# A change to a kernel

A Trainium2 kernel in raw Bass. Each change is traced through the code before it is run; then its result is given, and at the end why.

## The inputs

From the reference program:

~~~python
D_MODEL = 1024
BATCH = 1
SEQ = 256
DEPTH = 2
HEAD_DIM = 64
MLA_HEADS = 8
MLA_Q_RANK = 192
MLA_KV_RANK = 128
MLA_NOPE = 64
MLA_ROPE = 32
MLA_V = 64
ROPE_THETA = 10000.0
FOX_HEADS = 8
DSA_HEADS = 8
IDX_HEADS = 8
IDX_DIM = 32
DSA_MAX_TOPK = 256
N_BRANCH = 3
BRANCH_WIDTH = MLA_HEADS * MLA_V
D_FF = 2816
CONV_WIDTH = 3
Q_BLOCK = 128
LN_EPS = 1e-5
RMS_EPS = 1e-6
DEEPNORM_ALPHA = (2 * DEPTH) ** 0.25
DEEPNORM_BETA = (8 * DEPTH) ** -0.25
SPLIT_SIZES = (
    MLA_Q_RANK, MLA_KV_RANK, MLA_ROPE,
    FOX_HEADS * HEAD_DIM, FOX_HEADS * HEAD_DIM, FOX_HEADS * HEAD_DIM, FOX_HEADS,
    DSA_HEADS * HEAD_DIM, HEAD_DIM, HEAD_DIM,
    IDX_HEADS * IDX_DIM, IDX_DIM, IDX_HEADS,
    N_BRANCH * D_MODEL,
)
D_IN = sum(SPLIT_SIZES)
kernel_name = 'hybrid_mla_fox_dsa_deepnorm'
_drawn_inputs = setup_inputs
def setup_inputs(seed: int = 0) -> dict:
    key = jax.random.key(seed)
    ks = jax.random.split(key, 20)
    f32 = jnp.float32
    nrm = lambda k, shape, scale: jax.random.normal(k, shape, f32) * scale
    x = nrm(ks[0], (BATCH, SEQ, D_MODEL), 1.0)
    start = jax.random.randint(ks[1], (BATCH, 1), 0, 1024, dtype=jnp.int32)
    positions = start + jnp.arange(SEQ, dtype=jnp.int32)[None, :]
    w_in = nrm(ks[2], (DEPTH, D_MODEL, D_IN), D_MODEL ** -0.5)
    b_gate = nrm(ks[3], (DEPTH, N_BRANCH, D_MODEL), 0.02)
    b_forget = 1.0 + 3.0 * jax.random.uniform(ks[4], (DEPTH, FOX_HEADS), f32)
    mla_q_norm = 1.0 + nrm(ks[5], (DEPTH, MLA_Q_RANK), 0.02)
    mla_kv_norm = 1.0 + nrm(ks[6], (DEPTH, MLA_KV_RANK), 0.02)
    mla_w_uq = nrm(ks[7], (DEPTH, MLA_Q_RANK, MLA_HEADS * (MLA_NOPE + MLA_ROPE)), MLA_Q_RANK ** -0.5)
    mla_w_ukv = nrm(ks[8], (DEPTH, MLA_KV_RANK, MLA_HEADS * (MLA_NOPE + MLA_V)), MLA_KV_RANK ** -0.5)
    w_branch = nrm(ks[9], (DEPTH, N_BRANCH, BRANCH_WIDTH, D_MODEL), DEEPNORM_BETA * BRANCH_WIDTH ** -0.5)
    w_out = nrm(ks[10], (DEPTH, D_MODEL, D_MODEL), DEEPNORM_BETA * D_MODEL ** -0.5)
    ln1_g = 1.0 + nrm(ks[11], (DEPTH, D_MODEL), 0.02)
    ln1_b = nrm(ks[12], (DEPTH, D_MODEL), 0.02)
    ffn_w_up = nrm(ks[13], (DEPTH, D_MODEL, 2 * D_FF), D_MODEL ** -0.5)
    ffn_conv_w = nrm(ks[14], (DEPTH, CONV_WIDTH, D_FF), CONV_WIDTH ** -0.5)
    ffn_conv_b = nrm(ks[15], (DEPTH, D_FF), 0.02)
    ffn_w_down = nrm(ks[16], (DEPTH, D_FF, D_MODEL), DEEPNORM_BETA * D_FF ** -0.5)
    ln2_g = 1.0 + nrm(ks[17], (DEPTH, D_MODEL), 0.02)
    ln2_b = nrm(ks[18], (DEPTH, D_MODEL), 0.02)
    return {'x': x, 'positions': positions, 'w_in': w_in, 'b_gate': b_gate, 'b_forget': b_forget,
            'mla_q_norm': mla_q_norm, 'mla_kv_norm': mla_kv_norm, 'mla_w_uq': mla_w_uq, 'mla_w_ukv': mla_w_ukv,
            'w_branch': w_branch, 'w_out': w_out, 'ln1_g': ln1_g, 'ln1_b': ln1_b,
            'ffn_w_up': ffn_w_up, 'ffn_conv_w': ffn_conv_w, 'ffn_conv_b': ffn_conv_b, 'ffn_w_down': ffn_w_down,
            'ln2_g': ln2_g, 'ln2_b': ln2_b}
def setup_inputs(seed=0):
    import zlib
    import numpy as np
    out = dict(_drawn_inputs(seed))
    spreads = {}
    factors = {'b_gate': 8.0, 'mla_q_norm': 8.0, 'mla_kv_norm': 8.0, 'ffn_conv_b': 8.0}
    for name, (base, spread) in spreads.items():
        noise = np.random.default_rng([zlib.crc32(name.encode()), seed]).standard_normal(out[name].shape)
        drawn = base * np.exp(spread * noise) if base else spread * noise
        out[name] = __import__('jax').numpy.asarray(drawn.astype(out[name].dtype))
    for name, factor in factors.items():
        out[name] = (out[name] * factor).astype(out[name].dtype)
    return out
~~~

## The kernel

This version passes the check below. Parts that the changes do not touch are left out, as marked.

~~~python
from contextlib import ExitStack
import numpy as np
import concourse.bass as bass
from concourse import mybir
F32 = mybir.dt.float32
F32R = mybir.dt.float32r
BF16 = mybir.dt.bfloat16
I32 = mybir.dt.int32
ACT = mybir.ActivationFunctionType
ALU = mybir.AluOpType
AX = mybir.AxisListType
P = 128
T = 256
NT = T // P
DM = 1024
KD = DM // P
H = 8
NB = 3
HD = 64
ROPE = 32
HALF = ROPE // 2
QK = HD + ROPE
# ... lines 23 to 26 left out
FT = DFF // P
TOPK = T // 4
DEPTH = 2
ALPHA = float((2 * DEPTH) ** 0.25)
# ... lines 31 to 61 left out
ODD_NO = {s: i for i, s in enumerate(ODD_ORDER)}
N_ODD = len(ODD)
LAST_SLOT = SLOTS + LAG_V
B_GATE, B_S, B_PT, B_QK, B_ODD, B_O = (0, 1), 2, 3, 4, 5, (6, 7)
B_PROJ = [(0, 1, 4)[u % 3] for u in range(KD)] + [(2, 3, 0, 1, 4)[u % 5] for u in range((NB - 1) * KD)]
B_PROJ[-1] = B_ODD
B_R = ((2, 3), (0, 1))
B_X = ((4, 5), (6, 7))
B_LAT = (4, 5)
B_Z = ((0, 1), (2, 3), (0, 1), (2, 3), (0, 1), (6, 7))
B_KV = ((2, 3), (4, 5))
PER = dict(
    weights_hi=NP, weights_lo=NP, first_half_split=1, panel_used=NP,
    x_ready=4 * NT, x_turned=4 * NT, x_hi_ready=4 * NT, x_lo_ready=4 * NT,
    vectors_turned=1, vectors_ready=1, gate_bias_ready=1,
    z_product=NZ, z_even_ready=NZ, z_odd_ready=NZ,
    latent_squares=1, latent_rms=1, latents_normed=1, latents_turned=1, latents_scaled=1, latents_hi=1, latents_lo=1,
    mla_q_product=1, mla_q_ready=NT, rotations_ready=1, rotated=1, mla_kv_product=3, mla_kv_even_ready=2, mla_kv_odd_ready=2,
    forget_logits_ready=1, forget_logs_ready=1, log_forgets_ready=1, index_keys_copied=1, decay_operands_ready=1,
    gate_product=SLOTS // 2, gate_ready=SLOTS, head_turned=SLOTS, head_ready=SLOTS,
# ... lines 82 to 88 stand in the diff
                  ln1_g, ln1_b, w_up, conv_w, conv_b, w_down, ln2_g, ln2_b, out):
    ctx = ExitStack()
    with ctx:
        def sb(name, shape, dt=F32):
            return ctx.enter_context(nc.sbuf_tensor(name, shape, dt))
        def sem(name):
            return ctx.enter_context(nc.semaphore(name))
        s_weights_hi = sem("weights_hi")
        s_weights_lo = sem("weights_lo")
        s_first_half_split = sem("first_half_split")
        s_panel_used = sem("panel_used")
        s_x_ready = sem("x_ready")
        s_x_turned = sem("x_turned")
        s_x_hi_ready = sem("x_hi_ready")
        s_x_lo_ready = sem("x_lo_ready")
        s_vectors_turned = sem("vectors_turned")
        s_vectors_ready = sem("vectors_ready")
        s_gate_bias_ready = sem("gate_bias_ready")
        s_z_product = sem("z_product")
        s_z_even_ready = sem("z_even_ready")
        s_z_odd_ready = sem("z_odd_ready")
        s_latent_squares = sem("latent_squares")
        s_latent_rms = sem("latent_rms")
        s_latents_normed = sem("latents_normed")
        s_latents_turned = sem("latents_turned")
# ... lines 114 to 141 left out
        s_outputs_lo_ready = sem("outputs_lo_ready")
        s_index_head_added = sem("index_head_added")
        s_index_masked = sem("index_masked")
        s_selection_ready = sem("selection_ready")
        s_proj_product = sem("proj_product")
        s_proj_gated = sem("proj_gated")
        s_merged_added = sem("merged_added")
        s_merged_hi_ready = sem("merged_hi_ready")
        s_merged_lo_ready = sem("merged_lo_ready")
# ... lines 151 to 156 stand in the diff
        s_hidden_ready = sem("hidden_ready")
        s_hidden_hi_ready = sem("hidden_hi_ready")
        s_hidden_lo_ready = sem("hidden_lo_ready")
        loaded = [ctx.enter_context(nc.semaphore(f"w_loaded{i}")) for i in range(RAW)]
        s_in = ctx.enter_context(nc.semaphore("inputs_loaded"))
        s_x_in = [ctx.enter_context(nc.semaphore(f"x_loaded{t}")) for t in range(NT)]
        s_vecs = ctx.enter_context(nc.semaphore("vectors_loaded"))
        s_gb = ctx.enter_context(nc.semaphore("norm_vectors_loaded"))
        s_const = ctx.enter_context(nc.semaphore("constants_ready"))
# ... lines 166 to 168 left out
        def at(name, l, count):
            return l * PER[name] + count + BEFORE.get(name, 0)
# ... lines 171 to 174 left out
        x_tok = sb("x_tok", [P, NT, DM])
# ... lines 176 to 190 left out
        eps = sb("eps", [P, 2])
# ... lines 192 to 195 left out
        V_CW, V_CB, V_BG = 0, 3 * FT, 4 * FT
# ... lines 197 to 252 left out
                negm = sh("negm", [P, 2, NT])
        with ExitStack() as ffn:
            sf = sized(ffn)
            ht_hi = sf("ht_hi", [P, FT, T], F32R)
            ht_lo = sf("ht_lo", [P, FT, T], F32R)
            cv = sf("cv", [P, 2, T])
            ge = sf("ge", [P, 2, T])
            hf = sf("hf", [P, 2, T])
            res = sf("res", [P, NT, DM])
            ln_g = sf("ln_g", [P, DM])
# ... lines 263 to 269 stand in the diff
            pos_col = ss_("pos_col", [P, NT], I32)
            pos_f = ss_("pos_f", [P, T])
            pos_c = ss_("pos_c", [P, NT])
            freq = ss_("freq", [P, HALF])
            turns = ss_("turns", [P, NT, HALF])
        SPAN = (slice(0, P), slice(P, 3 * P))
        HEAD_ROWS = (QK, HD + 2, HD)
        ROUND = 1.5 * 2 ** 23
        TWO_PI = (6.28125, 0.0019340515136718750, float(np.float32(2 * np.pi - 6.28125 - 0.0019340515136718750)))
        PI_BELOW = 3.1415925
# ... lines 280 to 290 left out
        def x_half(t, half):
            k = KD // 2
            return ((slice(None), slice(k * half, k * half + k), slice(P * t, P * t + P)),
                    ps[:, B_X[t][half], :].rearrange("p (k t) -> p k t", t=P))
# ... lines 295 to 344 left out
        def panel_extents(p):
            if any(p in at for at in Z_AT):
                return [(P, slice(0, 4 * ZC))]
            if p == UQ_AT:
                return [(P, slice(0, H * QK)), (QR - P, slice(H * QK, 2 * H * QK))]
            if p == UKV_AT:
                return [(P, slice(0, 1024))]
            if p >= DOWN_AT:
                return [(P, slice(0, 512 * DOWN_K[(p - DOWN_AT) % len(DOWN_K)]))]
            return [(P, slice(0, PANEL))]
        FIRST_COLS = [slice(0, 2 * ZC), slice(2 * ZC, 3 * ZC), slice(3 * ZC, 4 * ZC)]
        block = ctx.enter_context(nc.Block())
        @block.sync
        def _(sp):
            for t in range(NT):
                sp.dma_start(x_tok[:, t, :], x[0, P * t:P * t + P, :]).then_inc(s_x_in[t], 16)
            with sp.Fori(0, DEPTH) as l:
                for p in range(NP):
                    sp.wait_ge(s_weights_lo, at("weights_lo", l, p - RAW + 1))
                    for dst, src in halves(l, p):
                        sp.dma_start(dst, src).then_inc(loaded[p % RAW], 16)
            for t in range(NT):
                for half in range(2):
                    cols = slice(512 * half, 512 * half + 512)
                    sp.wait_ge(s_x_ready, DEPTH * PER["x_ready"] + 2 * t + half + 1)
                    sp.dma_start(out[0, P * t:P * t + P, cols], x_tok[:, t, cols]).then_inc(s_out, 16)
            sp.wait_ge(s_out, 16 * 2 * NT)
        @block.tensor
        def _(pe):
            def product(dst, a_hi, a_lo, b_hi, b_lo, first, last):
                pe.matmul(dst, a_hi, b_hi, start=first, stop=False)
                pe.matmul(dst, a_hi, b_lo, start=False, stop=False)
                return pe.matmul(dst, a_lo, b_hi, start=False, stop=last)
            def panel(l, p, k, ncol):
                pe.wait_ge(s_weights_lo, at("weights_lo", l, p + 1))
                return view(w_hi, p % 2, k, ncol), view(w_lo, p % 2, k, ncol)
            def by_token(l, p, k_of, nk, ncol, lhs, banks, first, last):
                whi, wlo = panel(l, p, nk, ncol)
                for t in range(NT):
                    tok = slice(P * t, P * t + P)
# ... lines 385 to 389 left out
            def last_two_panels(l, p, k_of, nk, lhs, first):
# ... lines 391 to 393 left out
                for t, i, k in steps:
                    if t == 0 and k == 0:
                        pe.wait_ge(s_weights_lo, at("weights_lo", l, p + i + 1))
                    tok = slice(P * t, P * t + P)
                    whi, wlo = view(w_hi, (p + i) % 2, nk[i], 512), view(w_lo, (p + i) % 2, nk[i], 512)
                    ins = product(ps[:, B_R[1][t], :], lhs[0][:, k_of[i] + k, tok], lhs[1][:, k_of[i] + k, tok],
                                  whi[:, k, :], wlo[:, k, :], first and i == 0 and k == 0, i == 1 and k == nk[i] - 1)
                    if k == nk[i] - 1 and t == 1:
                        ins.then_inc(s_panel_used, 1)
                    elif k == nk[i] - 1 and i == 1:
                        ins.then_inc(s_residual_product, 1)
            def turn_x(l, j):
                for t in range(NT):
                    for half in range(2):
                        pe.wait_ge(s_x_ready, at("x_ready", l, 4 * j + 2 * t + half + 1))
                        for k in range(KD // 2):
                            kk = KD // 2 * half + k
                            ins = pe.transpose(ps[:, B_X[t][half], P * k:P * k + P], x_tok[:, t, P * kk:P * kk + P],
                                               ident[:])
                        ins.then_inc(s_x_turned, 1)
            def z_panel(l, i, half):
                if half == 0 and 2 <= i <= 4:
                    pe.wait_ge(s_z_even_ready, at("z_even_ready", l, i - 1))
                    pe.wait_ge(s_z_odd_ready, at("z_odd_ready", l, i - 1))
                if half == 0 and i == 5:
                    pe.wait_ge(s_mla_q_ready, at("mla_q_ready", l, NT))
                p = Z_AT[i][half]
                for t, ins in by_token(l, p, 4 * half, 4, ZC, (xt_hi, xt_lo), B_Z[i], half == 0, half == 1):
                    if half == 1 and t == 0:
# ... lines 423 to 431 left out
            def mla_queries(l):
# ... lines 433 to 435 left out
                for t in range(NT):
                    tok = slice(P * t, P * t + P)
                    for c in range(2):
                        for half, (n, kk) in enumerate(((P, 0), (QR - P, 2))):
                            cols = slice(H * QK * half + 384 * c, H * QK * half + 384 * c + 384)
                            ins = product(ps[:, 4 + 2 * t + c, 0:384], c_hi[0:n, kk, tok], c_lo[0:n, kk, tok],
                                          w_hi[0:n, s, cols], w_lo[0:n, s, cols], half == 0, half == 1)
# ... lines 443 to 445 left out
            def mla_keys(l):
# ... lines 447 to 450 left out
                for c in range(2):
                    if c == 1:
                        pe.wait_ge(s_mla_q_ready, at("mla_q_ready", l, 1))
                    for t in range(NT):
                        tok = slice(P * t, P * t + P)
                        cols = slice(512 * c, 512 * c + 512)
                        ins = product(ps[:, B_KV[c][t], :], c_hi[:, 1, tok], c_lo[:, 1, tok],
                                      w_hi[:, p % 2, cols], w_lo[:, p % 2, cols], True, True)
# ... lines 459 to 461 left out
            def gate_tile(l, s):
# ... lines 463 to 471 left out
                cols = slice(P * (s % 2), P * (s % 2) + P)
                for k in range(KD):
                    ins = product(ps[:, B_GATE[s % 2], 0:T], whi[:, k, cols], wlo[:, k, cols],
# ... lines 475 to 569 left out
            def values(l, hh):
# ... lines 571 to 580 left out
                cols, buf = slice(HD * h, HD * h + HD), hh % 2
                pe.matmul(ps[:, B_O[0], cols], pts[:, buf, 0:P], v[0], start=True, stop=True)
                pe.matmul(ps[:, B_O[1], cols], pts[:, buf, P:T], v[0], start=True, stop=False)
                pe.matmul(ps[:, B_O[1], cols], pts[:, buf, T:3 * P], v[1], start=False, stop=True).then_inc(s_head_output, 1)
            def branch_panel(l, q, tiles=range(4)):
# ... lines 586 to 589 left out
                for jj in tiles:
# ... lines 591 to 603 left out
                    for k in range(4):
                        cols = slice(P * jj, P * jj + P)
                        ins = product(dst, whi[:, k, cols], wlo[:, k, cols], ot_hi[:, 4 * n + k, :],
# ... lines 607 to 611 left out
            def ffn_up(l, f, slot, first):
# ... lines 613 to 616 left out
                for i in range(2):
                    for k in range(KD):
                        cols = slice(P * i, P * i + P)
                        ins = product(ps[:, slot, T * i:T * i + T], whi[:, k, cols], wlo[:, k, cols],
# ... lines 621 to 623 left out
            with pe.Fori(0, DEPTH) as l:
                turn_x(l, 0)
                pe.wait_ge(s_x_lo_ready, at("x_lo_ready", l, 4))
# ... lines 627 to 674 left out
                pe.wait_ge(s_x_lo_ready, at("x_lo_ready", l, 8))
# ... lines 676 to 690 left out
        def _(act):
            def split_hi(l, p):
# ... lines 693 to 695 left out
                for n, cols in panel_extents(p):
                    ins = act.activation(w_hi[0:n, p % 2, cols], raw[0:n, p % RAW, cols], ACT.Copy)
                ins.then_inc(s_weights_hi, 1)
            def x_hi(l, j, t):
                for half in range(2):
                    act.wait_ge(s_x_turned, at("x_turned", l, 4 * j + 2 * t + half + 1))
                    dst, src = x_half(t, half)
                    act.activation(xt_hi[dst], src, ACT.Copy).then_inc(s_x_hi_ready, 1)
            def z_out(l, i):
                act.wait_ge(s_z_product, at("z_product", l, i + 1))
                act.activation(z1[:, 0, ZC * i:ZC * i + ZC], ps[:, B_Z[i][0], 0:ZC], ACT.Copy).then_inc(s_z_even_ready, 1)
            def gate(l, s):
# ... lines 708 to 711 left out
                act.activation(gates[:, s, :], ps[:, B_GATE[s % 2], 0:T], ACT.Tanh,
                                   scale=0.5, bias=bg2[:, s:s + 1]).then_inc(s_gate_ready, 1)
            def head_out(l, s):
# ... lines 715 to 719 left out
                if b < 2:
                    ins = act.activation(qks[0:d, s % 2, :, :], ps[0:d, B_QK, :].rearrange("p (a t) -> p a t", a=2),
                                         ACT.Copy)
                else:
                    ins = act.activation(qks[0:d, s % 2, 0, :], ps[0:d, B_QK, 0:T], ACT.Copy, scale=HD ** -0.5)
                ins.then_inc(s_head_ready, 1)
            def odd_out(l, s):
                what, n = ODD[s]
                act.wait_ge(s_odd_product, at("odd_product", l, ODD_NO[s] + 1))
                if what == "iq":
                    ins = act.activation(iqt[:], ps[:, B_ODD, :].rearrange("p (b t) -> p b t", b=2), ACT.Copy)
                elif what == "ik":
                    for j in range(4):
                        act.activation(ikt[:, j, :], ps[:, B_ODD, 0:T], ACT.Copy, scale=group[:, j:j + 1])
                    ins = act.activation(skt[:], ps[0:HD, B_ODD, T:2 * T], ACT.Copy)
                elif what == "cum":
                    cum = ps[:, B_ODD, 0:2 * H].rearrange("p (t h) -> p t h", t=NT)
                    act.wait_ge(s_decay_operands_ready, at("decay_operands_ready", l, 1))
                    act.activation(fq_aug[:, :, :, HD], cum, ACT.Copy)
                    ins = act.activation(fk_aug[:, :, :, HD + 1], cum, ACT.Copy, scale=-1.0)
# ... lines 740 to 743 left out
                else:
                    b, t = divmod(n, NT)
                    ins = act.activation(ot_hi[:, 4 * b:4 * b + 4, P * t:P * t + P],
                                         odd_psum(s).rearrange("p (k t) -> p k t", k=4), ACT.Copy)
                ins.then_inc(s_odd_job_read, 1)
            def softmax_exp(l, hh):
# ... lines 750 to 752 left out
                    act.wait_ge(s_probs_turned, at("probs_turned", l, hh - 1))
                for t in range(NT):
                    cols = SPAN[t]
                    src = ssc[:, cols] if b == 2 else ps[:, B_S, cols]
                    ins = act.activation(prob[:, hh % 2, cols], src, ACT.Exp, bias=negm[:, hh % 2, t:t + 1],
                                         accum_out=rsum[:, b, t, h:h + 1])
                ins.then_inc(s_probs_ready, 1)
            def merged_hi(l, j):
                act.wait_ge(s_merged_added, at("merged_added", l, (NB - 2) * KD + j + 1))
# ... lines 762 to 769 stand in the diff
                                   scale=column(vec_t, V_CW + 2 * FT, f)).then_inc(s_conv_first_tap, 1)
            def gelu(l, f, buf, first):
                act.wait_ge(s_conv_ready, at("conv_ready", l, f + 1))
                if not first:
                    act.wait_ge(s_hidden_ready, at("hidden_ready", l, f - 1))
                act.activation(ge[:, buf, :], cv[:, buf, :], ACT.Gelu, bias=column(vec_t, V_CB, f)).then_inc(s_gelu_ready, 1)
            def hidden_hi(l, f, buf):
                act.wait_ge(s_hidden_ready, at("hidden_ready", l, f + 1))
                act.activation(tile_at(ht_hi, f), hf[:, buf, :], ACT.Copy).then_inc(s_hidden_hi_ready, 1)
            def load_vectors(l):
# ... lines 780 to 785 left out
                    (vecs[V_QN + 1:V_QN + 2, 0:QR - P], q_norm[one, P:QR]),
                    (vecs[V_KN:V_END, :], kv_norm[one]),
                    (bfor[:], b_forget[one].rearrange("a h -> (a h)").partition_broadcast(P)),
                ):
                    act.dma_start(dst, src).then_inc(s_vecs, 16)
            def load_norm(l, g, b):
                one = bass.ds(l, 1)
                act.dma_start(ln_g[:], g[one].rearrange("a d -> (a d)").partition_broadcast(P)).then_inc(s_gb, 16)
                act.dma_start(ln_b[:], b[one].rearrange("a d -> (a d)").partition_broadcast(P)).then_inc(s_gb, 16)
            act.dma_start(pos_row[:], positions.partition_broadcast(P)).then_inc(s_in, 16)
            act.dma_start(pos_col[:], positions.rearrange("a (t p) -> p (a t)", p=P),
                          allow_slow_non_contiguous=True).then_inc(s_in, 16)
            act.wait_ge(s_setup, 1)
# ... lines 799 to 805 stand in the diff
                x_hi(l, 0, 1)
                load_vectors(l)
                for p in range(GATE_AT):
                    split_hi(l, p + 1)
                    if p == 0:
                        act.wait_ge(s_vectors_turned, at("vectors_turned", l, 1))
                        act.activation(vec_t[:], ps[:, 2, 0:P], ACT.Copy).then_inc(s_vectors_ready, 1)
                    if p in Z_LAST:
                        z_out(l, Z_LAST.index(p))
                    if p == 2:
                        act.wait_ge(s_latent_squares, at("latent_squares", l, 1))
                        act.activation(small[:, 4:6], small[:, 0:2], ACT.Sqrt, scale=1.0 / QR, bias=eps[:, 1:2])
                        act.activation(small[:, 6:8], small[:, 2:4], ACT.Sqrt, scale=1.0 / KVR,
                                           bias=eps[:, 1:2]).then_inc(s_latent_rms, 1)
                    if p == 4:
                        act.wait_ge(s_latents_scaled, at("latents_scaled", l, 1))
                        act.activation(c_hi[:, 0:2, :], c_f[:, 0:2, :], ACT.Copy)
                        act.activation(c_hi[0:QR - P, 2, :], c_f[0:QR - P, 2, :], ACT.Copy).then_inc(s_latents_hi, 1)
                    if p == UQ_AT:
# ... lines 825 to 827 left out
                        for t in range(NT):
# ... lines 829 to 832 left out
                            act.activation(q_tok[:, t, :].rearrange("p (c n) -> p c n", c=2),
                                               ps[:, 4 + 2 * t:6 + 2 * t, 0:384], ACT.Copy, scale=QK ** -0.5).then_inc(s_mla_q_ready, 1)
                    if p == UKV_AT:
                        for c in range(2):
                            act.wait_ge(s_mla_kv_product, at("mla_kv_product", l, 2 * c + 1))
                            kd, ks, vd, vs = keys_values(c, 0)
                            act.activation(kd, ks, ACT.Copy)
                            act.activation(vd, vs, ACT.Copy).then_inc(s_mla_kv_even_ready, 1)
                    if p == Z_AT[4][1] + 1:
# ... lines 842 to 844 left out
                        act.activation(fl[:], fe[:], ACT.Ln, bias=1.0).then_inc(s_forget_logs_ready, 1)
# ... lines 846 to 862 left out
                merged_hi(l, 1)
                split_hi(l, OUT_AT)
                merged_hi(l, 2)
                merged_hi(l, 3)
                for q in range(3):
                    split_hi(l, OUT_AT + q + 1)
                    if q == 0:
                        for j in range(KD // 2, KD):
                            merged_hi(l, j)
                    if q == 1:
# ... lines 873 to 882 stand in the diff
                        split_hi(l, UP_AT + f + 1)
                    if f >= 1:
                        gelu(l, f - 1, (f - 1) % 2, f < 3)
                    if f >= 2:
                        hidden_hi(l, f - 2, f % 2)
                    conv_first(l, f, f % 2)
                for p in range(DOWN_AT, NP):
                    if p < NP - 1:
                        split_hi(l, p + 1)
                    if p == DOWN_AT:
                        gelu(l, FT - 1, (FT - 1) % 2, False)
                        hidden_hi(l, FT - 2, FT % 2)
                        hidden_hi(l, FT - 1, (FT - 1) % 2)
# ... lines 896 to 901 stand in the diff
            def split_lo(l, p):
                dve.wait_ge(s_weights_hi, at("weights_hi", l, p + 1))
                for n, cols in panel_extents(p):
                    ins = dve.tensor_tensor(w_lo[0:n, p % 2, cols], raw[0:n, p % RAW, cols],
                                            w_hi[0:n, p % 2, cols].bitcast(F32), ALU.subtract)
                ins.then_inc(s_weights_lo, 1)
            def x_lo(l, j):
                for t in range(NT):
                    for half in range(2):
                        dve.wait_ge(s_x_hi_ready, at("x_hi_ready", l, 4 * j + 2 * t + half + 1))
                        dst, src = x_half(t, half)
                        dve.tensor_tensor(xt_lo[dst], src, xt_hi[dst].bitcast(F32), ALU.subtract)\
# ... lines 914 to 917 left out
            def rms_sums(l):
                dve.drain()
                dve.wait_ge(s_z_even_ready, at("z_even_ready", l, 1))
                for t in range(NT):
                    for i, (c, n) in enumerate(((C_CQ, QR), (C_CKV, KVR))):
                        z = z1[:, t, c:c + n]
                        ins = dve.tensor_tensor_reduce(cn[:, t, c:c + n], z, z, 1.0, 0.0, ALU.mult, ALU.add,
                                                       accum_out=small[:, 2 * i + t:2 * i + t + 1])
                ins.then_inc(s_latent_squares, 1)
            def rms_scale(l):
                dve.wait_ge(s_latent_rms, at("latent_rms", l, 1))
                dve.reciprocal(small[:, 8:12], small[:, 4:8])
                dve.drain()
                for t in range(NT):
                    for i, (c, n) in enumerate(((C_CQ, QR), (C_CKV, KVR))):
                        ins = dve.tensor_scalar(cn[:, t, c:c + n], z1[:, t, c:c + n],
                                                small[:, 8 + 2 * i + t:9 + 2 * i + t], None, ALU.mult)
                ins.then_inc(s_latents_normed, 1)
            def latent_gain(l):
                dve.wait_ge(s_latents_turned, at("latents_turned", l, 1))
                dve.tensor_scalar(c_f[:, 0, :], ps[:, B_LAT[0], 0:T], vec_t[:, V_QN:V_QN + 1], None, ALU.mult)
                dve.tensor_scalar(c_f[:, 1, :], ps[:, B_LAT[0], T:2 * T], vec_t[:, V_KN:V_KN + 1], None, ALU.mult)
                r = QR - P
                dve.tensor_scalar(c_f[0:r, 2, :], ps[0:r, B_LAT[1], 0:T], vec_t[0:r, V_QN + 1:V_QN + 2], None,
                                      ALU.mult).then_inc(s_latents_scaled, 1)
            def latent_lo(l):
                dve.wait_ge(s_latents_hi, at("latents_hi", l, 1))
                dve.tensor_tensor(c_lo[:, 0:2, :], c_f[:, 0:2, :], c_hi[:, 0:2, :].bitcast(F32), ALU.subtract)
                r = QR - P
                dve.tensor_tensor(c_lo[0:r, 2, :], c_f[0:r, 2, :], c_hi[0:r, 2, :].bitcast(F32),
                                      ALU.subtract).then_inc(s_latents_lo, 1)
            def rotate(first, second, c, s, tmp, out1, out2):
                for i, (a, b) in enumerate(((first, c), (second, s), (first, s), (second, c))):
                    dve.tensor_tensor(tmp[i], a, b, ALU.mult)
                dve.drain()
                dve.tensor_tensor(out1, tmp[0], tmp[1], ALU.subtract)
                return dve.tensor_tensor(out2, tmp[2], tmp[3], ALU.add)
# ... lines 955 to 966 left out
            def forget_logits(l):
                dve.drain()
                dve.wait_ge(s_z_even_ready, at("z_even_ready", l, 5))
                dve.tensor_tensor(fx[:], z1[:, :, C_FL:C_FL + H], bfor[:, None, :].broadcast_to([P, NT, H]), ALU.add)
                dve.drain()
                dve.scalar_tensor_tensor(fe[:], fx[:], -1.0, fx[:], ALU.mult, ALU.min).then_inc(s_forget_logits_ready, 1)
            def log_forget(l):
                dve.wait_ge(s_forget_logs_ready, at("forget_logs_ready", l, 1))
                dve.scalar_tensor_tensor(fx[:], fx[:], 0.0, fl[:], ALU.min, ALU.subtract).then_inc(s_log_forgets_ready, 1)
# ... lines 976 to 982 left out
            def index_scores(l, n):
# ... lines 984 to 988 left out
                for j, h in enumerate(hs):
                    w = z1[:, t, C_IW + h:C_IW + h + 1]
                    r = rel[:, n % 2, keys * j:keys * j + keys]
                    if h == 0:
                        ins = dve.tensor_scalar(ix[:, SPAN[t]], r, w, None, ALU.mult)
                    else:
                        if j:
                            dve.drain()
                        ins = dve.scalar_tensor_tensor(ix[:, SPAN[t]], r, w, ix[:, SPAN[t]], ALU.mult, ALU.add)
# ... lines 998 to 1003 left out
            def selection(l):
                dve.tensor_scalar(selm[:], ixw[:], (LOWEST + TAKEN) / 2, MASKED, ALU.is_gt, ALU.mult)
                dve.drain()
                dve.tensor_tensor(selm[:, 0:P], selm[:, 0:P], mask_b[:], ALU.add)
                dve.tensor_tensor(selm[:, T:3 * P], selm[:, T:3 * P], mask_b[:], ALU.add).then_inc(s_selection_ready, 1)
            def row_max(l, hh):
# ... lines 1010 to 1013 left out
                for t in range(NT):
                    src = ps[:, B_S, SPAN[t]]
                    if b == 2:
                        dve.scalar_tensor_tensor(ssc[:, SPAN[t]], dist[:, t, 0:P * (t + 1)], -(2.0 ** -(8 * (h + 1) / H)),
                                                 src, ALU.mult, ALU.add)
# ... lines 1019 to 1029 left out
            def normalise(l, b):
# ... lines 1031 to 1033 left out
                dve.reciprocal(rinv[:], rsum[:, b])
                dve.drain()
                for t in range(NT):
                    ins = dve.tensor_tensor(o_tok[:, t, :].rearrange("p (h n) -> p h n", h=H),
                                            ps[:, B_O[t], :].rearrange("p (h n) -> p h n", h=H),
                                            rinv[:, t, :][:, :, None].broadcast_to([P, H, HD]), ALU.mult)
                ins.then_inc(s_outputs_normed, 1)
            def turned_lo(l, s):
                b, t = divmod(ODD[s][1], NT)
                dve.wait_ge(s_odd_job_read, at("odd_job_read", l, ODD_NO[s] + 1))
                dst = (slice(None), slice(4 * b, 4 * b + 4), slice(P * t, P * t + P))
                dve.tensor_tensor(ot_lo[dst], odd_psum(s).rearrange("p (k t) -> p k t", k=4),
                                      ot_hi[dst].bitcast(F32), ALU.subtract).then_inc(s_outputs_lo_ready, 1)
            def merge(l, q, tiles=range(4)):
# ... lines 1048 to 1050 left out
                for jj in tiles:
# ... lines 1052 to 1059 left out
                    dve.scalar_tensor_tensor(dst, gates[:, u, :], 1.0, proj_psum(u), ALU.add, ALU.mult).then_inc(s_proj_gated, 1)
            def merged_lo(l, j):
                dve.wait_ge(s_merged_hi_ready, at("merged_hi_ready", l, j + 1))
                dve.scalar_tensor_tensor(mg_lo[:, j, :], merged[:, j, :], 0.5, mg_hi[:, j, :].bitcast(F32),
                                             ALU.mult, ALU.subtract).then_inc(s_merged_lo_ready, 1)
            def residual(l, j, c, t):
                cols = slice(512 * c, 512 * c + 512)
                dve.drain()
                if t == 0:
                    dve.wait_ge(s_residual_product, at("residual_product", l, 2 * j + c + 1))
# ... lines 1070 to 1072 left out
                dve.scalar_tensor_tensor(res[:, t, cols], x_tok[:, t, cols], ALPHA, ps[:, B_R[c][t], :],
                                         ALU.mult, ALU.add)
                dve.drain()
                dve.bn_stats(stats[:, t, c, :], res[:, t, cols])
            def norm(l, j):
                for t in range(NT):
                    residual(l, j, 1, t)
                    dve.drain()
                    dve.bn_aggr(mv[:, t, :], stats[:, t, :, :]).then_inc(s_variances_ready, 1)
                    dve.drain()
# ... lines 1083 to 1095 stand in the diff
                dve.scalar_tensor_tensor(cv[:, buf, 1:T], ps[:, buf, 0:T - 1], column(vec_t, V_CW + FT, f),
                                         cv[:, buf, 1:T], ALU.mult, ALU.add)
                dve.drain()
                dve.scalar_tensor_tensor(cv[:, buf, 2:T], ps[:, buf, 0:T - 2], column(vec_t, V_CW, f),
                                             cv[:, buf, 2:T], ALU.mult, ALU.add).then_inc(s_conv_ready, 1)
            def hidden(l, f, buf, first):
                dve.wait_ge(s_gelu_ready, at("gelu_ready", l, f + 1))
                if not first:
                    dve.wait_ge(s_hidden_hi_ready, at("hidden_hi_ready", l, f - 1))
                dve.tensor_tensor(hf[:, buf, :], ge[:, buf, :], ps[:, buf, T:2 * T], ALU.mult).then_inc(s_hidden_ready, 1)
            def hidden_lo(l, f, buf):
                dve.wait_ge(s_hidden_hi_ready, at("hidden_hi_ready", l, f + 1))
                dve.tensor_tensor(tile_at(ht_lo, f), hf[:, buf, :], tile_at(ht_hi, f).bitcast(F32),
                                      ALU.subtract).then_inc(s_hidden_lo_ready, 1)
            dve.memset(eps[:, 0:1], LN_EPS)
            dve.memset(eps[:, 1:2], RMS_EPS)
# ... lines 1112 to 1116 left out
            for i in range(RAW):
                dve.memset(mv[:, i // 2, i % 2:i % 2 + 1], 0.0).then_inc(s_weights_lo, 1)
# ... lines 1119 to 1125 left out
            for t in range(NT):
                dve.tensor_scalar(dist[:, t, :], pos_f[:], pos_c[:, t:t + 1], None, ALU.subtract)
                dve.tensor_scalar(ang[:, t, :], freq[:], pos_c[:, t:t + 1], None, ALU.mult)
            dve.drain()
            dve.scalar_tensor_tensor(dist[:], dist[:], -1.0, dist[:], ALU.mult, ALU.max)
            dve.tensor_scalar(turns[:], ang[:], 1.0 / (2 * np.pi), ROUND, ALU.mult, ALU.add)
            dve.drain()
            dve.tensor_scalar(turns[:], turns[:], -ROUND, None, ALU.add)
            dve.drain()
            for part in TWO_PI:
                dve.scalar_tensor_tensor(ang[:], turns[:], -part, ang[:], ALU.mult, ALU.add)
                dve.drain()
            dve.tensor_scalar(angc[:], ang[:], np.pi / 2, None, ALU.add)
            dve.drain()
            dve.tensor_scalar(turns[:], angc[:], np.pi, -2 * np.pi, ALU.is_gt, ALU.mult)
            dve.drain()
            dve.tensor_tensor(angc[:], angc[:], turns[:], ALU.add)
# ... lines 1143 to 1146 left out
            with dve.Fori(0, DEPTH) as l:
                x_lo(l, 0)
                for part, cols in enumerate(FIRST_COLS[1:]):
# ... lines 1150 to 1152 left out
                    ins = dve.tensor_tensor(w_lo[:, 0, cols], raw[:, 0, cols], w_hi[:, 0, cols].bitcast(F32), ALU.subtract)
                ins.then_inc(s_weights_lo, 1)
                for p in range(GATE_AT):
# ... lines 1156 to 1158 left out
                    if p == 0:
                        dve.wait_ge(s_vectors_ready, at("vectors_ready", l, 1))
                        dve.tensor_scalar(bg2[:], vec_t[:, V_BG:V_BG + NB * KD], 0.5, None,
                                          ALU.mult).then_inc(s_gate_bias_ready, 1)
# ... lines 1163 to 1252 left out
        def _(pool):
# ... lines 1254 to 1258 left out
                               pattern=[[-1, P]], channel_multiplier=1).then_inc(s_pool, 1)
            pool.affine_select(out=mask_b[:], in_=mask_b[:], compare_op=ALU.is_ge, fill=MASKED, base=0,
                               pattern=[[-1, P]], channel_multiplier=1).then_inc(s_const, 1)
            pool.affine_select(out=tri[:, 0:P], in_=tri[:, 0:P], compare_op=ALU.is_ge, fill=0.0, base=0,
                               pattern=[[1, P]], channel_multiplier=-1).then_inc(s_const, 1)
            pool.wait_ge(s_pool, 2)
            pool.tensor_copy(ident_b[:], ident[:]).then_inc(s_const, 1)
            def take_wait():
                pool.tensor_tensor(waited[:], group[:, 0:1], group[:, 0:1], ALU.mult)
# ... lines 1268 to 1274 stand in the diff
                split_lo(0, FIRST_COLS[0]).then_inc(s_first_half_split, 1)
                pool.wait_ge(s_z_even_ready, at("z_even_ready", l, 3))
                pool.wait_ge(s_z_odd_ready, at("z_odd_ready", l, 3))
                take_wait()
                for t in range(NT):
                    for dst, c, scale in ((fq_aug, C_FQ, HD ** -0.5), (fk_aug, C_FK, 1.0)):
                        pool.tensor_scalar(dst[:, t, :, 0:HD], z1[:, t, c:c + H * HD].rearrange("p (h n) -> p h n", h=H),
                                           scale, None, ALU.mult)
                pool.memset(fq_aug[:, :, :, HD + 1], 1.0)
                pool.memset(fk_aug[:, :, :, HD], 1.0).then_inc(s_decay_operands_ready, 1)
                pool.wait_ge(s_index_head_added, at("index_head_added", l, 2))
                take_wait()
                pool.affine_select(out=ixw[:, SPAN[0]], in_=ix[:, SPAN[0]], compare_op=ALU.is_ge, fill=LOWEST,
                                       base=0, pattern=[[-1, P]], channel_multiplier=1).then_inc(s_index_masked, 1)
                pool.wait_ge(s_index_head_added, at("index_head_added", l, 6))
                take_wait()
                pool.affine_select(out=ixw[:, SPAN[1]], in_=ix[:, SPAN[1]], compare_op=ALU.is_ge, fill=LOWEST,
                                       base=P, pattern=[[-1, T]], channel_multiplier=1).then_inc(s_index_masked, 1)
                for u in range(KD, NB * KD):
                    pool.wait_ge(s_proj_gated, at("proj_gated", l, u + 1))
                    if u >= 2 * KD:
# ... lines 1296 to 1303 stand in the diff
def kernel(**inputs):
    import concourse.bacc as bacc
    from concourse.bass_utils import run_bass_kernel_spmd
    nc = bacc.Bacc("TRN2", target_bir_lowering=False, num_devices=1)
    arrays = {n: np.ascontiguousarray(inputs[n]) for n in _ARGS}
    args = [nc.dram_tensor(n, a.shape, mybir.dt.from_np(a.dtype), kind="ExternalInput").ap() for n, a in arrays.items()]
    out = nc.dram_tensor("out", arrays["x"].shape, F32, kind="ExternalOutput").ap()
    build_program(nc, *args, out)
    return run_bass_kernel_spmd(nc, [arrays], core_ids=[0]).results[0]["out"]
~~~

## The check

Each version is built for the chip and then run in the instruction-level simulator with its race detector on. The run must end, and the outputs must be finite and agree with the reference within bounds. A version can fail by a data race, a semaphore race, a deadlock, NaN or inf, wrong values, a read of memory that it has not written, or a refusal by the build. The simulator fills memory that was never written with NaN and refuses most reads of bytes that still belong to an earlier tile. The race detector takes semaphore waits and drains, with what follows from them, as order. Queue order serves between TensorE's matmuls and transposes, except in the row-tile case below; on another engine it does not order a compute instruction's write after an earlier compute instruction's read, whatever the distance. It also counts as data races, when nothing orders them, two engines on one PSUM bank and 32-partition quadrant, reads included; two matmuls from different row tiles of one tiling mode into one bank and quadrant; and two Pool instructions in which different Q7 cores both read or both write the same 16 partitions, the cores being counted from each operand's start partition. A wait on an engine's compute instruction covers its earlier compute instructions. Most reads of SBUF or PSUM bytes last written under another tensor's name are refused, padding included.

## Change 1, to the kernel above

~~~diff
--- before.py
+++ after.py
@@ -82,7 +82,7 @@
     scores_ready=SLOTS, maxima_ready=SLOTS, probs_ready=SLOTS, probs_turned=SLOTS, turned_probs_ready=SLOTS, head_output=SLOTS, outputs_normed=NB,
     odd_product=N_ODD, odd_job_read=N_ODD, outputs_lo_ready=NB * NT, index_head_added=6, index_masked=NT, selection_ready=1,
     proj_product=NB * KD * 3 // 4, proj_gated=NB * KD, merged_added=(NB - 1) * KD, merged_hi_ready=KD, merged_lo_ready=KD,
-    residual_product=4, variances_ready=2 * NT, deviations_ready=2 * NT,
+    residual_product=4, variances_ready=2 * NT, deviations_ready=2 * NT, centred=2, scaled=4,
     conv_first_tap=FT, conv_ready=FT, gelu_ready=FT, hidden_ready=FT, hidden_hi_ready=FT, hidden_lo_ready=FT,
 )
 def build_program(nc, x, positions, w_in, b_gate, b_forget, q_norm, kv_norm, w_uq, w_ukv, w_branch, w_out,
@@ -151,6 +151,8 @@
         s_residual_product = sem("residual_product")
         s_variances_ready = sem("variances_ready")
         s_deviations_ready = sem("deviations_ready")
+        s_centred = sem("centred")
+        s_scaled = sem("scaled")
         s_conv_first_tap = sem("conv_first_tap")
         s_conv_ready = sem("conv_ready")
         s_gelu_ready = sem("gelu_ready")
@@ -263,7 +265,9 @@
             ln_b = sf("ln_b", [P, DM])
             stats = sf("stats", [P, NT, 2, 6])
             mv = sf("mv", [P, NT, 2])
-            lnv = sf("lnv", [P, NT, 4])
+            dev = sf("dev", [P, NT])
+            rdev = sf("rdev", [P, NT])
+            scratch = sf("scratch", [P, 4])
         with ExitStack() as start:
             ss_ = sized(start)
             pos_row = ss_("pos_row", [P, T], I32)
@@ -762,8 +766,12 @@
                 act.activation(mg_hi[:, j, :], merged[:, j, :], ACT.Copy, scale=0.5).then_inc(s_merged_hi_ready, 1)
             def deviation(l, j, t):
                 act.wait_ge(s_variances_ready, at("variances_ready", l, NT * j + t + 1))
-                act.activation(lnv[:, t, 0:1], mv[:, t, 1:2], ACT.Sqrt,
-                               bias=eps[:, 0:1]).then_inc(s_deviations_ready, 1)
+                act.activation(dev[:, t:t + 1], mv[:, t, 1:2], ACT.Sqrt, bias=eps[:, 0:1]).then_inc(s_deviations_ready, 1)
+            def norm_scale(l, j):
+                act.wait_ge(s_centred, at("centred", l, j + 1))
+                for half in range(2):
+                    cols = slice(512 * half, 512 * half + 512)
+                    act.activation(res[:, 0, cols], res[:, 0, cols], ACT.Copy, scale=rdev[:, 0:1]).then_inc(s_scaled, 1)
             def conv_first(l, f, buf):
                 act.wait_ge(s_panel_used, at("panel_used", l, UP_AT + f + 1))
                 act.activation(cv[:, buf, :], ps[:, buf, 0:T], ACT.Copy,
@@ -799,7 +807,7 @@
             for t in range(NT):
                 act.wait_ge(s_x_in[t], 16)
                 for half in range(2):
-                    act.activation(lnv[:, t, half:half + 1], eps[:, 0:1], ACT.Copy).then_inc(s_x_ready, 1)
+                    act.activation(scratch[:, 2 * t + half:2 * t + half + 1], eps[:, 0:1], ACT.Copy).then_inc(s_x_ready, 1)
             with act.Fori(0, DEPTH) as l:
                 x_hi(l, 0, 0)
                 split_hi(l, 0)
@@ -873,10 +881,11 @@
                         act.wait_ge(s_merged_lo_ready, at("merged_lo_ready", l, KD))
                         load_norm(l, ln1_g, ln1_b)
                 deviation(l, 0, 0)
+                norm_scale(l, 0)
                 split_hi(l, UP_AT)
-                x_hi(l, 1, 0)
                 deviation(l, 0, 1)
                 split_hi(l, UP_AT + 1)
+                x_hi(l, 1, 0)
                 x_hi(l, 1, 1)
                 for f in range(FT):
                     if f > 0:
@@ -896,6 +905,7 @@
                     if p == DOWN_AT + 1:
                         load_norm(l, ln2_g, ln2_b)
                 deviation(l, 1, 0)
+                norm_scale(l, 1)
                 deviation(l, 1, 1)
         @block.vector
         def _(dve):
@@ -1083,13 +1093,18 @@
                     dve.wait_ge(s_gb, 16 * (4 * l + 2 * j + 2))
                     for half in range(2):
                         cols = slice(512 * half, 512 * half + 512)
-                        dve.scalar_tensor_tensor(res[:, t, cols], res[:, t, cols], mv[:, t, 0:1], ln_g[:, cols],
-                                                 ALU.subtract, ALU.mult)
+                        ins = dve.scalar_tensor_tensor(res[:, t, cols], res[:, t, cols], mv[:, t, 0:1], ln_g[:, cols],
+                                                       ALU.subtract, ALU.mult)
                         if half == 0:
                             dve.wait_ge(s_deviations_ready, at("deviations_ready", l, NT * j + t + 1))
-                            dve.reciprocal(lnv[:, t, 1:2], lnv[:, t, 0:1])
+                            dve.reciprocal(rdev[:, t:t + 1], dev[:, t:t + 1])
+                        if t == 0:
+                            if half == 1:
+                                ins.then_inc(s_centred, 1)
+                            continue
                         dve.drain()
-                        dve.scalar_tensor_tensor(x_tok[:, t, cols], res[:, t, cols], lnv[:, t, 1:2], ln_b[:, cols],
+                        dve.wait_ge(s_x_ready, at("x_ready", l, 4 * j + 2 + half))
+                        dve.scalar_tensor_tensor(x_tok[:, t, cols], res[:, t, cols], rdev[:, t:t + 1], ln_b[:, cols],
                                                  ALU.mult, ALU.add).then_inc(s_x_ready, 1)
             def conv_rest(l, f, buf):
                 dve.wait_ge(s_conv_first_tap, at("conv_first_tap", l, f + 1))
@@ -1268,7 +1283,13 @@
             def split_lo(p, cols):
                 return pool.tensor_tensor(w_lo[:, p % 2, cols], raw[:, p % RAW, cols],
                                           w_hi[:, p % 2, cols].bitcast(F32), ALU.subtract)
+            def norm_bias(l, j):
+                for half in range(2):
+                    cols = slice(512 * half, 512 * half + 512)
+                    pool.wait_ge(s_scaled, at("scaled", l, 2 * j + half + 1))
+                    pool.tensor_tensor(x_tok[:, 0, cols], res[:, 0, cols], ln_b[:, cols], ALU.add).then_inc(s_x_ready, 1)
             pool.wait_ge(s_const, N_CONST)
+            pool.wait_ge(s_x_ready, 4)
             pool.wait_ge(s_weights_lo, RAW)
             with pool.Fori(0, DEPTH) as l:
                 pool.wait_ge(s_weights_hi, at("weights_hi", l, 1))
@@ -1296,8 +1317,10 @@
                         pool.wait_ge(s_merged_added, at("merged_added", l, u - 2 * KD + 1))
                     pool.tensor_tensor(merged[:, u % KD, :], merged[:, u % KD, :], gated[:, u % NGATED, :],
                                        ALU.add).then_inc(s_merged_added, 1)
+                norm_bias(l, 0)
                 pool.wait_ge(s_weights_hi, at("weights_hi", l, UP_AT + 1))
                 split_lo(UP_AT, slice(0, PANEL)).then_inc(s_weights_lo, 1)
+                norm_bias(l, 1)
     return nc
 _ARGS = ["x", "positions", "w_in", "b_gate", "b_forget", "mla_q_norm", "mla_kv_norm", "mla_w_uq", "mla_w_ukv",
          "w_branch", "w_out", "ln1_g", "ln1_b", "ffn_w_up", "ffn_conv_w", "ffn_conv_b", "ffn_w_down", "ln2_g", "ln2_b"]
~~~

### Trace

1. Hunks in order.
- `PER` gains `centred=2`, `scaled=4`, with semaphores `s_centred`, `s_scaled`.
- `lnv` [P,NT,4] becomes `dev`, `rdev` [P,NT] and `scratch` [P,4].
- ACT `deviation` writes `dev`. New `norm_scale` scales `res[:,0]` in place by `rdev[:,0:1]`, two increments of `s_scaled`.
- ACT's start increments of `s_x_ready` write `scratch`.
- ACT order: `norm_scale` after `deviation(l, j, 0)`; `x_hi(l, 1, 0)` moves behind `split_hi(l, UP_AT + 1)`.
- DVE `norm`: t = 0 stops after centring; t = 1 gains a wait on `s_x_ready`.
- Pool: new `norm_bias` writes `x_tok[:,0]` and increments `s_x_ready`; it waits for 4 at the start; it is called twice per layer.

2. Space and names. `lnv` held 8 floats per partition, 32 bytes. The new three hold 2+2+4 = 8 floats. There is no growth in the number of floats. `dev` is written by `deviation` before the reciprocal reads it, `rdev` by the reciprocal before ACT and DVE read it, and `scratch` is never read. The overlay of the attention region on those last bytes is left out.

3. Operand legality. The `ACT.Copy` with a [P,1] scale in SBUF has the form already used with `group[:, j:j+1]`. The Pool add has all three operands in SBUF, fp32, 512 columns, so no PSUM is touched. Each Q7 core works on its own 16 partitions.

4. Does `s_centred` cover everything ACT reads? DVE at t = 0: half 0 centres columns 0..511, waits for the deviation, issues `dve.reciprocal(rdev[:, t:t + 1], dev[:, t:t + 1])`; half 1 centres 512..1023 and that instruction carries `ins.then_inc(s_centred, 1)`. No instruction comes between `ins` and its increment in half 1. A wait on it covers the reciprocal and half 0. Counts: `at("centred", l, j + 1)` gives 1, 2, 3, 4 for (0,0), (0,1), (1,0), (1,1), one increment each.

5. Does ACT wait in a circle? `deviation(l, j, 0)` needs only the t = 0 variance; DVE needs that deviation; `norm_scale` follows. `deviation(l, j, 1)` comes later and DVE needs it only at t = 1. Pool waits for `scaled` 4l + 2j + half + 1: 1, 2, 3, 4, then 5 to 8. Increments per norm are two. No cycle is seen; the two waits inside `split_hi` that are left out cannot be checked.

6. Counts of `s_x_ready`. ACT raises it to 4 at the start. `turn_x(0, 0)` waits for `at("x_ready", 0, 1..4)`. The `BEFORE` table is left out, but a nonzero entry here would make this first wait ask for more than 4 before any norm can have run, so the entry is 0. The output waits agree: 2·8 + 1..4 = 17..20, and 4 + 4·4 = 20. So norm (l, j) must produce 8l+4j+5 and +6 for t = 0 (Pool), then +7 and +8 for t = 1 (DVE). The initial four are ordered before Pool's by `pool.wait_ge(s_x_ready, 4)`.

7. What keeps DVE's t = 1 increments behind Pool's t = 0 ones? The line is `dve.wait_ge(s_x_ready, at("x_ready", l, 4 * j + 2 + half))`.
- l=0, j=0, half 0: waits for 2. The semaphore already holds 4 from the start. Pool's second increment would make it 6.
- l=0, j=0, half 1: waits for 3, also long past.
- l=0, j=1: waits for 6 and 7, while the semaphore stands at 8 from the earlier norm; Pool's pair brings 9 and 10.
- l=1, j=1: waits for 14 and 15, with 16 already there.
In every trip the target is four short and the wait never blocks.

8. Could another path supply the order? DVE at t = 1 waits for `deviations_ready` NT·j + 2, which ACT raises after `norm_scale`. That orders DVE after both scalings, not after Pool's additions, since ACT waits for nothing from `norm_bias` in between. At j = 1 ACT goes directly from `norm_scale(l, 1)` to `deviation(l, 1, 1)`. At j = 0 `split_hi(l, UP_AT)` lies between; Pool's `split_lo(UP_AT, ...)` answers that panel afterwards and is not waited for by `deviation`. The residual products come from PE before any of this. The omitted lines in `residual` cannot be read, but the earlier kernel had no Pool norm work to wait for.

9. Consequence at the readers. PE in `turn_x(0, 1)`, t = 0, half 0, waits for 5. From 4, either Pool's half 0 increment or DVE's t = 1 half 0 increment can meet it. Wait 6 for half 1 is alike: Pool half 0 plus DVE half 0 meet it while Pool is still writing `x_tok[:, 0, 512:1024]`. For the last norm, the output DMA waits 17 and 18 have the same doubt. Timing is close: by the formula for DVE, an SBUF pass of 512 fp32 takes about 0.7 µs, while the two-input Pool add costs about 2.6 cycles per element, roughly 1.1 µs. So DVE's first t = 1 store may well finish ahead of Pool's second add at j = 1.

10. Remaining places. Reuse of `rdev`, `res` and `ln_b` by the next norm depends on PE having seen all four increments (8, 12, 16), which does cover both engines. Pool's overwrite of `x_tok[:,0]` follows DVE's residual reads through centred and scaled. The moved `x_hi(l, 1, 0)` still waits for `x_turned` 5 and 6. No further fault.

11. Weighing. The structural finding is that two engines increment `s_x_ready` with no order between them, since the intended ordering wait is four too low. This holds on every schedule as a missing order. The stale read of `x_tok[:,0]` by PE or the output DMA is its possible result, and would show as a data race or wrong values only where DVE does overtake. The forecast is a semaphore race, with a data race as the next likeliest label.

Verdict before the run: it fails with a semaphore race (chance of passing: 4 in 100).

### Result

The version failed with a semaphore race.

~~~text
SemaphoreRace: DVE (I-6803) increments semaphore 104:x_ready from 6 to 7 and is not ordered after PE (I-3181)'s wait for it >= 5, which can be met by Pool (I-7402) (incremented it to 5) and also by this update: on hardware the wait may pass after either.
~~~

## Trying a fix

Step 7 found this fault: DVE's 6 to 7 is the first t = 1 store, Pool's increment to 5 its half 0 add, and PE's wait for 5 is `turn_x(0, 1)`. DVE's target must count the four starting increments, so 4j + 6 + half.

~~~diff
--- before.py
+++ after.py
@@ -1104,5 +1104,5 @@
                             continue
                         dve.drain()
-                        dve.wait_ge(s_x_ready, at("x_ready", l, 4 * j + 2 + half))
+                        dve.wait_ge(s_x_ready, at("x_ready", l, 4 * j + 6 + half))
                         dve.scalar_tensor_tensor(x_tok[:, t, cols], res[:, t, cols], rdev[:, t:t + 1], ln_b[:, cols],
                                                  ALU.mult, ALU.add).then_inc(s_x_ready, 1)
~~~

DVE's half 0 now waits for 6, 10, 14 and 18, which need both Pool additions of that norm; half 1 adds only DVE's own preceding increment. Thus every DVE increment follows the Pool increments that PE or the output DMA counts. Pool needs only the scalings, which precede the second deviation, so no circle appears. The main risk is a race hidden so far, likeliest around Pool's later `split_lo(UP_AT, ...)` and the left-out DVE splits. Chance of passing: 84 in 100.

The patched version passed the check.

The run confirms the raised targets in this check; the patched version was not run on a chip. The patch cures the missing order and keeps the split of work, but DVE's t = 1 stores no longer overlap Pool's additions. "Pool needs only the scalings" is false: `norm_bias` also follows Pool's earlier queue and its waits. That no circle appears rests in part on left-out lines; the pass bears it out. A wait in ACT for 4j + 6 before `deviation(l, j, 1)` would be another place for the order; it was not run.

## Why change 1 failed

The rule comes from how a count is read: an increment that a wait did not count is safe when it is ordered after the wait, or after the increments that the wait counted. DVE's stores were ordered after neither. Before the change DVE alone made the increments of every norm, in one order.

A chip could be harmed: a semaphore only counts, so PE or the output DMA could read a half of `x_tok[:,0]` that Pool has not written. That overtaking is not run.

The trace in hindsight. The forecast was right. Step 7 decided it, and step 8 ruled out the deviation as a substitute order.

Step 6 is false where it says "a nonzero entry here would make this first wait ask for more than 4". Only a positive entry does; -1 would ask for 0 to 3. The first failure and the pass of the patched version both fit an entry of 0.

Step 5 rested on left-out waits in `split_hi`, and step 8 on unseen lines of `residual`; the message confirms the missing order. Step 8's "The residual products come from PE before any of this" is not shown by the printed code: `s_residual_product` is raised at t = 0 alone, so PE's t = 1 product may still be running while the t = 0 norm work goes on. The product waits for none of Pool's additions in the printed lines, so the conclusion stands. The durations in step 9 are estimates, not run. The pass of the patched version supports step 10's finding of no further fault in the check.

To carry over. When part of a producer's work moves to another engine that increments the same counting semaphore, find what orders the increments that a consumer's wait does not count after that wait, or after the increments that it counts. Where this is a wait on the same semaphore, its target must include the start increments and the other engine's increments that the consumer counts. A target already met by increments that the waiting engine is ordered after orders nothing new, and unless another path gives the order, either engine's increment can meet the consumer's wait.
